# A change to a kernel

A Trainium2 kernel in raw Bass. Each change is traced through the code before it is run; then its result is given, and at the end why.

## The inputs

From the reference program:

~~~python
D_MODEL = 1024
BATCH = 1
SEQ = 1024
DEPTH = 1
HEAD_DIM = 64
N_HEADS = 8
N_KV_HEADS = 2
GQA_GROUP = N_HEADS // N_KV_HEADS
ATTN_WIDTH = N_HEADS * HEAD_DIM
KV_WIDTH = N_KV_HEADS * HEAD_DIM
POOL_WIDTH = D_MODEL // 2
POOL_WINDOWS = (2, 4, 8, 16)
N_POOL_GROUPS = len(POOL_WINDOWS)
POOL_GROUP_DIM = POOL_WIDTH // N_POOL_GROUPS
MAX_POOL_WINDOW = max(POOL_WINDOWS)
IN_WIDTH = ATTN_WIDTH + 2 * KV_WIDTH + POOL_WIDTH
MIX_WIDTH = ATTN_WIDTH + POOL_WIDTH
WINDOW = 128
BLOCK = 128
ROT_DIM = HEAD_DIM // 4
ROPE_THETA = 500000.0
D_FF = 4 * D_MODEL
N_MOD = 6
EPS = 1e-6
MAX_START = 1024
kernel_name = "hybrid_swa_sink_pool_adaln_block"
_drawn_inputs = setup_inputs
def setup_inputs(seed: int = 0) -> dict:
    key = jax.random.key(seed)
    ks = jax.random.split(key, 20)
    f32 = jnp.float32
    nrm = lambda k, shape, s: jax.random.normal(k, shape, f32) * s
    x = nrm(ks[0], (BATCH, SEQ, D_MODEL), 1.0)
    c = nrm(ks[1], (BATCH, D_MODEL), 1.0)
    start = jax.random.randint(ks[2], (BATCH, 1), 0, MAX_START, dtype=jnp.int32)
    positions = (start + jnp.arange(SEQ, dtype=jnp.int32)[None, :]).astype(jnp.int32)
    return {
        "x": x,
        "c": c,
        "positions": positions,
        "w_ada": nrm(ks[3], (DEPTH, D_MODEL, N_MOD * D_MODEL), 0.5 * D_MODEL ** -0.5),
        "b_ada": nrm(ks[4], (DEPTH, N_MOD * D_MODEL), 0.01),
        "norm1_g": 1.0 + nrm(ks[5], (DEPTH, D_MODEL), 0.05),
        "w_in": nrm(ks[6], (DEPTH, D_MODEL, IN_WIDTH), D_MODEL ** -0.5),
        "q_norm_g": 1.0 + nrm(ks[7], (DEPTH, HEAD_DIM), 0.05),
        "k_norm_g": 1.0 + nrm(ks[8], (DEPTH, HEAD_DIM), 0.05),
        "attn_sinks": nrm(ks[9], (DEPTH, N_HEADS), 0.5),
        "pool_w": nrm(ks[10], (DEPTH, N_POOL_GROUPS, POOL_GROUP_DIM, POOL_GROUP_DIM), POOL_GROUP_DIM ** -0.5),
        "pool_scale": 1.0 + nrm(ks[11], (DEPTH, POOL_WIDTH), 0.1),
        "w_o": nrm(ks[12], (DEPTH, MIX_WIDTH, D_MODEL), MIX_WIDTH ** -0.5),
        "norm2_g": 1.0 + nrm(ks[13], (DEPTH, D_MODEL), 0.05),
        "w_mlp_in": nrm(ks[14], (DEPTH, D_MODEL, D_FF), D_MODEL ** -0.5),
        "w_mlp_out": nrm(ks[15], (DEPTH, D_FF, D_MODEL), D_FF ** -0.5),
    }
def setup_inputs(seed=0):
    import zlib
    import numpy as np
    out = dict(_drawn_inputs(seed))
    spreads = {}
    factors = {'b_ada': 3.505,
     'norm1_g': 5.162,
     'q_norm_g': 8.0,
     'k_norm_g': 8.0,
     'attn_sinks': 200.0,
     'pool_scale': 2.726,
     'norm2_g': 7.256}
    for name, (base, spread) in spreads.items():
        noise = np.random.default_rng([zlib.crc32(name.encode()), seed]).standard_normal(out[name].shape)
        drawn = base * np.exp(spread * noise) if base else spread * noise
        out[name] = __import__('jax').numpy.asarray(drawn.astype(out[name].dtype))
    for name, factor in factors.items():
        out[name] = (out[name] * factor).astype(out[name].dtype)
    return out
~~~

## The kernel

This version passes the check below. Parts that the changes do not touch are left out, as marked.

~~~python
from contextlib import ExitStack
import concourse.bass as bass
import numpy as np
from concourse import mybir
P = 128
F32 = mybir.dt.float32
F32R = mybir.dt.float32r
BF16 = mybir.dt.bfloat16
I32 = mybir.dt.int32
ALU = mybir.AluOpType
ACT = mybir.ActivationFunctionType
AX_X = mybir.AxisListType.X
HEAD_DIM = 64
# ... lines 14 to 22 left out
SH1, SC1, G1, SH2, SC2, G2 = range(6)
# ... lines 24 to 33 left out
def build(nc, x, c, positions, w_ada, b_ada, norm1_g, w_in, q_norm_g, k_norm_g, attn_sinks,
          pool_w, pool_scale, w_o, norm2_g, w_mlp_in, w_mlp_out, out):
    S, D = x.shape[1], x.shape[2]
    IN = w_in.shape[2]
    FF = w_mlp_in.shape[2]
    NH = attn_sinks.shape[1]
    PW = pool_scale.shape[1]
    AW = NH * HEAD_DIM
    KVW = (IN - AW - PW) // 2
    NKV = KVW // HEAD_DIM
    G = NH // NKV
    NP = pool_w.shape[1]
    NT = S // P
    KD = D // P
    NBLK = FF // FB
    NK = KD // 2
# ... lines 50 to 52 left out
    QKV = AW + 2 * KVW
    SCALE = HEAD_DIM ** -0.5
# ... lines 55 to 62 left out
    with ExitStack() as ctx:
        def sem(name):
            return ctx.enter_context(nc.semaphore(name))
        def sb(name, shape, dt=F32):
            return ctx.enter_context(nc.sbuf_tensor(name, shape, dt))
        KB = 1024
        def over(name, shape, at, dt=F32):
            with ExitStack() as hold:
                if at:
                    hold.enter_context(nc.sbuf_tensor(name + "_below", [P, at // 4], F32))
                return hold.enter_context(nc.sbuf_tensor(name, shape, dt))
        ident = sb("ident", [P, P])
        ones = sb("ones", [P, P])
        small = sb("small", [P, 256])
        cols = sb("cols", [P, 72])
        a1, b1, a2, b2 = (small[:, 8 * j:8 * j + 8] for j in range(4))
        silu = small[:, 32:40]
        ctmp = small[:, 40:48]
# ... lines 81 to 86 left out
        sink = small[:, 100:108]
        nsink = small[:, 108:116]
# ... lines 89 to 95 left out
        AT_SLOTS, AT_RAW, AT_ACC, AT_R, AT_H, AT_TOP = 0, 32 * KB, 48 * KB, 52 * KB, 132 * KB, 196 * KB
        slots = over("slots", [P, NT, D], AT_SLOTS)
        raw = over("raw", [P, RING, 1024], AT_RAW)
        acc = over("acc", [P, D], AT_ACC)
        with ExitStack() as mix_ctx:
            mix_ctx.enter_context(nc.sbuf_tensor("below_mix", [P, AT_R // 4], F32))
            def mb(name, shape, dt=F32):
                return mix_ctx.enter_context(nc.sbuf_tensor(name, shape, dt))
            wih = mb("w_in_hi", [P, KD, IN], F32R)
            wil = mb("w_in_lo", [P, KD, IN], F32R)
            xh = mb("xh", [P, 2, D])
            hTh = mb("hT_hi", [P, KD, P], F32R)
# ... lines 108 to 118 left out
            poolw = mb("pool_w", [P, NP, P])
# ... lines 120 to 122 left out
            gqk = mb("gqk", [P, 2, HEAD_DIM])
# ... lines 124 to 139 left out
        TL = over("t_sums_lo", [P, 3, NK, HS], AT_SLOTS, F32R)
        TH = over("t_sums_hi", [P, 3, NK, HS], AT_R + 36 * KB, F32R)
# ... lines 142 to 159 left out
        psum = ctx.enter_context(nc.psum_tensor("psum", [P, 8, 512], F32))
        windows = psum[:, 1:3, 0:2 * BAND].rearrange("p b (g s) -> p b g s", s=BAND)
        def bank(j):
            return psum[:, j, :]
        def banks(j):
            return psum[:, j:j + 2, :].rearrange("p b n -> p (b n)")
# ... lines 166 to 168 left out
        stream += [("wqkv", k) for k in range(KD)]
# ... lines 170 to 176 left out
        place = {piece: n for n, piece in enumerate(stream)}
        assert EARLY % WIDE == RING and (len(stream) - EARLY) % RING == 0
# ... lines 179 to 184 stand in the diff
            if n < EARLY:
                return n % WIDE, n // WIDE + 1, n - WIDE
            m = n - EARLY
            return m % RING, EARLY_USE + m // RING + 1, n - RING
        def piece_at(n):
# ... lines 190 to 196 stand in the diff
        cols_ready = sem("cols_ready")
        exp_c = sem("exp_c")
# ... lines 199 to 201 left out
        poolw_ready = sem("poolw_ready")
        posf_ready = sem("posf_ready")
        mask_ready = sem("mask_ready")
        mod_summed = sem("mod_summed")
        job_summed = sem("job_summed")
        g1_in = sem("g1_in")
        mod_turned = sem("mod_turned")
        sc1_turned = sem("sc1_turned")
        mod_taken = sem("mod_taken")
        wu_hi, wu_lo = sem("wu_hi"), sem("wu_lo")
        wqkv_hi, wqkv_lo = sem("wqkv_hi"), sem("wqkv_lo")
        wo_hi = sem("wo_hi")
# ... lines 214 to 220 stand in the diff
        q_done, kv_done = sem("q_done"), sem("kv_done")
        q_squared, kv_squared, qk_sums, qk_root = sem("q_squared"), sem("kv_squared"), sem("qk_sums"), sem("qk_root")
# ... lines 223 to 273 left out
        DOWN = ("P1", "P6", "P2", "P7", "P5", "P4", "P3")
# ... lines 275 to 329 left out
        def op2_made(eng, n):
            if n in POOL_STEPS:
                eng.wait_ge(op2_lo_pool, POOL_STEPS.index(n) + 1)
            else:
                eng.wait_ge(op2_lo_dve, n + 1 - sum(m < n for m in POOL_STEPS))
        class Chain:
            def __init__(self, eng, s, base=0):
                self.eng, self.s, self.n, self.base = eng, s, 0, base
            def step(self, ins):
                ins.then_inc(self.s, 1)
                self.n += 1
            def wait(self):
                self.eng.wait_ge(self.s, self.base + self.n)
        def x2_part(i):
            return 0 if i < 4 else 1 if i < 7 else 2
        def landed(eng, piece):
            n = place[piece]
            buf, use, _ = buffer_of(n)
            eng.wait_ge(raw_in[buf], 16 * use)
            return piece_at(n)
        def wo_lo_made(eng, k):
            if k in WO_DVE:
                eng.wait_ge(wo_lo_dve, WO_DVE.index(k) + 1)
            else:
                eng.wait_ge(wo_lo_pool, WO_POOL.index(k) + 1)
        def freed(eng, n):
            before = buffer_of(n)[2]
# ... lines 357 to 364 stand in the diff
                eng.wait_ge(x2_ready, k + 1)
            elif kind == "wo":
                wo_lo_made(eng, k)
            else:
                eng.wait_ge({"wu": wu_lo, "wqkv": wqkv_lo}[kind], k + 1)
        def source(kind, k):
            if kind == "wu":
                return win[:, 2 * k:2 * k + 2, QKV:IN]
            if kind == "wqkv":
                return win[:, k, 0:QKV]
# ... lines 375 to 390 left out
        rows = pr[:, 0, :, :].rearrange("p h n -> p (h n)")[:, 0:P]
        posi = pr[:, 1, :, :].rearrange("p h n -> p (h n)")[:, 0:P].bitcast(I32)
        scale_row = pr[:, 1, :, :].rearrange("p h n -> p (h n)")[:, 512:1024]
        cin = small[:, 192:200]
        acc_sc = squares[:, :]
# ... lines 396 to 398 left out
        def _(sp):
            def load(n):
                kind, k = stream[n]
                freed(sp, n)
                sp.dma_start(target(kind, piece_at(n)), source(kind, k)).then_inc(raw_in[buffer_of(n)[0]], 16)
            def load_x(t):
                if t >= 2:
                    sp.wait_ge(h_lo, 2 * (t - 1))
                sp.dma_start(xh[:, t % 2, :], x_rows[t * P:(t + 1) * P, :]).then_inc(x_in[t % 2], 16)
            sp.dma_start(cin, c[0].rearrange("(p k) -> p k", k=KD)).then_inc(c_in, 16)
            first_job = place[("sh2", 0)]
            for n in range(first_job):
# ... lines 411 to 418 stand in the diff
                        load(first_job + 4 * t + j)
            def keep_x2(i):
                sp.wait_ge(x2_ready, i + 1)
                sp.dma_start(x2_scr[i], slots[:, i, :]).then_inc(x2_kept[x2_part(i)], 16)
            for n in range(place[("wo", 0)], len(stream)):
                kind, k = stream[n]
                if (kind, k) == ("wo", 4):
                    sp.wait_ge(kv_done, NT)
                    sp.dma_start(g1b[:, :], b_ada[:, G1 * D:G1 * D + D].to_broadcast([P, D])).then_inc(g1_in, 16)
# ... lines 428 to 543 left out
            sp.wait_ge(out_quad[2], 64)
        @block.scalar
# ... lines 546 to 560 stand in the diff
                    act.wait_ge(x_squared, t)
                nc.scalar.activation(junk, xh[:, t % 2, :], ACT.Square,
                                     accum_out=ssx[:, t:t + 1]).then_inc(x_squared, 1)
            def scale_x(t):
# ... lines 565 to 591 stand in the diff
                    act.wait_ge(pv_done, 2 * i + kv - 1)
                for blk in range(1 if i == 0 else 2):
                    nc.scalar.copy(pTh[:, kv, blk, :, :].rearrange("p h q -> p (h q)"), bank(4 + blk)).then_inc(pT_hi, 1)
            def shift_attn(i, kv):
# ... lines 596 to 598 left out
                for e in range(2):
                    ins = nc.scalar.copy(dst[64 * e:64 * e + 64, 2 * kv:2 * kv + 2, :],
                                         o[64 - 64 * e:128 - 64 * e, :, e, :])
                ins.then_inc(attn_shifted, 1)
            def exps(i, kv):
                act.wait_ge(max_ready, 2 * i + kv + 1)
                w = P if i == 0 else 2 * P
                for h in range(G):
                    hh = kv * G + h
                    nc.scalar.activation(pr[:, kv, h, 0:w], pr[:, kv, h, 0:w], ACT.Exp,
                                         bias=negm[:, hh:hh + 1], scale=SCALE, accum_out=den[:, hh:hh + 1])
                nc.scalar.activation(es[:, kv * G:kv * G + G], earg[:, kv * G:kv * G + G], ACT.Exp).then_inc(exped, 1)
            def hi_qk(i):
# ... lines 612 to 618 left out
                nc.scalar.copy(kT[:, :, 0, i % 2, :],
                               psum[:, 2, 0:NKV * P].rearrange("p (g n) -> p g n", g=NKV)).then_inc(qk_hi, 1)
            def keep_pout(i):
                act.wait_ge(pout_done, i + 1)
                nc.scalar.copy(slots[:, i, D - PW:D], bank(7)).then_inc(pout_kept, 1)
            def hi_wo(k):
                a = landed(act, ("wo", k))
                nc.scalar.copy(woh[:, k, :], a).then_inc(wo_hi, 1)
            def hi_mix(i, h):
# ... lines 628 to 633 left out
                nc.scalar.copy(mTh[:, 4 * h:4 * h + 4, :],
                               slots[:, i, 512 * h:512 * h + 512].rearrange("p (k n) -> p k n", n=P)).then_inc(mix_hi, 1)
            for t in range(NT):
# ... lines 637 to 639 left out
                if t >= 2:
                    act.wait_ge(band_done, t - 1)
# ... lines 642 to 654 stand in the diff
                    act.wait_ge(qk_sums, t)
                nc.scalar.activation(squares[:, 0:AW], bank(6), ACT.Square).then_inc(q_squared, 1)
# ... lines 657 to 659 left out
                nc.scalar.activation(squares[:, AW:AW + KVW], psum[:, 3, 0:KVW], ACT.Square).then_inc(kv_squared, 1)
                if t >= 4:
                    act.wait_ge(pv_done, 2 * (t - 2))
                nc.scalar.copy(vv[:, t % 4, :, 0, :],
                               psum[:, 3, KVW:2 * KVW].rearrange("p (g d) -> p g d", g=NKV)).then_inc(v_hi, 1)
                if t == NT - 1:
                    hi_mix(0, 0)
                if t >= 2:
# ... lines 668 to 674 stand in the diff
                act.wait_ge(x_squared, min(t + 2, NT))
                nc.scalar.copy(pooledT[:, :].rearrange("p (b g s) -> p b g s", b=2, s=P),
# ... lines 677 to 696 left out
            def scale_x2(i):
                act.wait_ge(x2_root, i + 1)
                nc.scalar.activation(hx[:, :], slots[:, i, :], ACT.Copy, scale=r2[:, i:i + 1]).then_inc(x2_scaled, 1)
# ... lines 700 to 702 left out
            def make_h2_half(i):
                act.wait_ge(x2_turned, 2 * i + 2)
                for j in range(4):
                    k = NK + j
                    ins = nc.scalar.activation(h2F[:, i, 1, k, :], x2T_bank(i, 1)[:, j * P:(j + 1) * P], ACT.Identity,
                                               bias=b2[:, k:k + 1], scale=a2[:, k:k + 1])
# ... lines 709 to 870 left out
            for b in range(HEAD, NBLK):
                last = b + 1 == NBLK
# ... lines 873 to 891 left out
            for n in range(5, STEPS):
                hi_step(n)
                if n == NBLK + 4:
                    for j in range(4):
                        act.wait_ge(tile_done, 4 * (NBLK - 1) + j + 1)
                        nc.scalar.copy(yR[:, j, :], bank(j)).then_inc(y_first, 1)
        @block.vector
        def _(dve):
            own_d = Chain(dve, own["dve"])
            v = nc.vector
            v.memset(ones[:, :], 1.0).then_inc(ident_made, 1)
            dve.wait_ge(exp_c, 1)
            own_d.step(v.tensor_scalar(ctmp, ctmp, 1.0, None, ALU.add))
# ... lines 905 to 912 stand in the diff
                    v.tensor_scalar(target_acc, a, silu[:, 0:1], None, ALU.mult).then_inc(done, 1)
                else:
                    v.scalar_tensor_tensor(out=target_acc, in0=a, scalar=silu[:, k:k + 1], in1=target_acc,
                                           op0=ALU.mult, op1=ALU.add).then_inc(done, 1)
            def angles():
# ... lines 918 to 924 left out
                own_d.wait()
                own_d.step(v.tensor_scalar(a1_, a0, float(1 / (2 * np.pi)), ROUND_MAGIC, ALU.mult, ALU.add))
                own_d.wait()
                own_d.step(v.tensor_scalar(a2_, a1_, -ROUND_MAGIC, None, ALU.add))
                own_d.wait()
                for part in (TWO_PI_1, TWO_PI_2, TWO_PI_3):
                    own_d.step(v.scalar_tensor_tensor(out=a0, in0=a2_, scalar=-part, in1=a0, op0=ALU.mult, op1=ALU.add))
                    own_d.wait()
                own_d.step(v.tensor_scalar(a0, a0, PI_LIMIT, -PI_LIMIT, ALU.min, ALU.max))
                own_d.wait()
                own_d.step(v.tensor_scalar(a3, a0, -1.0, None, ALU.mult))
                own_d.wait()
# ... lines 937 to 1004 stand in the diff
                    dve.wait_ge(pT_hi, p_blocks(i, kv, blk))
                    v.tensor_tensor(pTl[:, kv, blk, :, :].rearrange("p h q -> p (h q)"), bank(4 + blk),
                                    pTh[:, kv, blk, :, :].rearrange("p h q -> p (h q)").bitcast(F32),
                                    ALU.subtract).then_inc(pT_lo, 1)
            def add_attn(i, kv):
                dve.wait_ge(attn_shifted, 2 * i + kv + 1)
                o = attn_bank(i, kv).rearrange("p (m e q) -> p m e q", e=2, q=P)
                for e in range(2):
                    r = slice(64 * e, 64 * e + 64)
# ... lines 1014 to 1061 left out
            def add_carry(t):
                dve.wait_ge(pooled_kept, t + 1)
                c4 = carry[:, :, :].rearrange("p (b g) s -> p b g s", b=2)
                if t >= 1:
                    head = pooledT[:, :].rearrange("p (b g s) -> p b g s", b=2, s=P)[:, :, :, 0:MAX_WINDOW]
                    dve.wait_ge(carry_kept, t)
                    v.tensor_tensor(head, head, c4, ALU.add).then_inc(carry_added, 1)
                    dve.wait_ge(carry_added, t)
                v.tensor_copy(c4, windows[:, :, :, P:BAND]).then_inc(carry_kept, 1)
            def add_job_pieces(pieces):
                for n in pieces:
# ... lines 1073 to 1079 stand in the diff
            for t in range(NT):
                if t >= 2:
                    maxes(t - 2, 0)
# ... lines 1083 to 1089 stand in the diff
                    own_d.wait()
                    if t == 4:
                        own_d.step(v.scalar_tensor_tensor(out=a2, in0=a2, scalar=1.0, in1=cols[:, 56:64],
                                                          op0=ALU.add, op1=ALU.mult))
                        own_d.wait()
# ... lines 1095 to 1111 left out
                v.tensor_reduce(ssq, squares[:, 0:AW + KVW]
                                .rearrange("p (h d) -> p h d", d=HEAD_DIM), AX_X, ALU.add).then_inc(qk_sums, 1)
# ... lines 1114 to 1127 left out
                v.tensor_tensor(qkn[:, 0:NH, :], bank(6).rearrange("p (h d) -> p h d", d=HEAD_DIM),
                                bcast(rq[:, 0:NH], 2, HEAD_DIM), ALU.mult).then_inc(q_normed, 1)
# ... lines 1130 to 1142 left out
            def make_h2_half(i):
                dve.wait_ge(x2_turned, 2 * i + 1)
                for k in range(NK):
                    ins = v.tensor_scalar(h2F[:, i, 1, k, :], x2T_bank(i, 0)[:, k * P:(k + 1) * P],
                                          a2[:, k:k + 1], b2[:, k:k + 1], ALU.mult, ALU.add)
                ins.then_inc(h2_half[0], 1)
            def make_x2(i):
                dve.wait_ge(wo_used, 2 * i + 2)
                v.tensor_tensor(slots[:, i, :], banks(1 if i % 2 else 6), g1b[:, :], ALU.mult).then_inc(x2_gated, 1)
                a = landed(dve, ("x", i))
                dve.wait_ge(x2_gated, i + 1)
# ... lines 1154 to 1160 stand in the diff
                if k == 0:
                    v.tensor_scalar(acc[:, :], g2in[:, :], silu[:, 0:1], None, ALU.mult).then_inc(job_summed, 1)
                else:
# ... lines 1164 to 1170 stand in the diff
            maxes(NT - 2, 0)
            lo_wo(2)
# ... lines 1173 to 1176 left out
            lo_wo(4)
            lo_qk(NT - 1)
# ... lines 1179 to 1185 stand in the diff
            dve.wait_ge(mod_taken, 4)
            make_x2(0)
# ... lines 1188 to 1208 left out
            def sum_pair(j):
# ... lines 1210 to 1215 left out
                at = slice(j * P, (j + 1) * P)
# ... lines 1217 to 1368 left out
            def gather(n):
                name, first = DOWN[n], 4 * (n % 2)
# ... lines 1371 to 1408 left out
            for j in range(4):
                y_done("E", j)
                v.tensor_tensor(yU[:, j, :], yU[:, j, :], g2b[:, HS:D], ALU.mult).then_inc(y_mixed, 1)
# ... lines 1412 to 1414 left out
            for j in range(4):
                dve.wait_ge(tile_done, 4 * (STEPS - LAST) + LAST * (j + 1))
                y_done("Ex", j)
                v.tensor_tensor(yU[:, j, :], bank(j), yU[:, j, :], ALU.add).then_inc(y_mixed, 1)
        @block.gpsimd
        def _(pool):
# ... lines 1421 to 1423 left out
            own_p.wait()
            g.affine_select(out=ident[:, :], in_=ident[:, :], compare_op=ALU.not_equal, fill=1.0, base=0,
# ... lines 1426 to 1436 stand in the diff
                                       pattern=[[1, P]], channel_multiplier=-1))
            own_p.step(g.affine_select(out=mask[:, P:2 * P], in_=mask[:, P:2 * P], compare_op=ALU.is_ge, fill=MASKED, base=0,
                                       pattern=[[-1, P]], channel_multiplier=1))
            own_p.wait()
            g.tensor_copy(mask[:, 2 * P:3 * P], mask[:, 0:P]).then_inc(mask_ready, 1)
            def band_of(i, cut, base):
                w, n = POOL_WINDOWS[i], cut.shape[1]
                own_p.step(g.affine_select(out=cut, in_=cut, compare_op=ALU.is_ge, fill=0.0, base=base,
                                           pattern=[[1, n]], channel_multiplier=-1))
                own_p.wait()
                own_p.step(g.affine_select(out=cut, in_=cut, compare_op=ALU.is_ge, fill=0.0, base=w - 1 - base,
                                           pattern=[[-1, n]], channel_multiplier=1))
                own_p.wait()
# ... lines 1450 to 1454 left out
            own_p.wait()
            for i, w in enumerate(POOL_WINDOWS):
                for s in range(w - 1):
                    own_p.step(g.memset(band[:, i, s:s + 1], float(np.float32(1.0) / np.float32(s + 1))))
                own_p.wait()
                band_of(i, band[:, i, 0:P], 0)
                own_p.step(less_token(i, P))
                own_p.wait()
                own_p.step(g.memset(band[:, i, P:BAND], 1.0 / w))
                own_p.wait()
# ... lines 1465 to 1468 left out
            def normalise(i, kv):
                pool.wait_ge(den_ready, 2 * i + kv + 1)
                w = P if i == 0 else 2 * P
                r = slice(kv * G, kv * G + G)
                g.tensor_tensor(pr[:, kv, :, 0:w], pr[:, kv, :, 0:w], bcast(rden[:, r], 2, w), ALU.mult).then_inc(normed, 1)
            def root(dst, src, n, done):
                own_p.step(g.tensor_scalar(dst, src, 1.0 / n, EPS, ALU.mult, ALU.add))
                own_p.wait()
                g.tensor_tensor(dst, dst, mhalf[:, 0:dst.shape[1]], ALU.pow).then_inc(done, 1)
            def root_x(t):
# ... lines 1479 to 1486 stand in the diff
                                ALU.subtract).then_inc(wo_lo_pool, 1)
# ... lines 1488 to 1494 stand in the diff
                pool.wait_ge(qk_sums, t + 1)
                if t >= 1:
                    pool.wait_ge(k_normed, t)
                root(rq, ssq, HEAD_DIM, qk_root)
# ... lines 1499 to 1501 left out
                own_p.step(g.tensor_tensor(qkn[:, 0:NH, :], qkn[:, 0:NH, :], bcast(gqk[:, 0, :], 1, NH), ALU.mult))
                own_p.step(g.tensor_tensor(qkn[:, NH:NHD, :], qkn[:, NH:NHD, :], bcast(gqk[:, 1, :], 1, 2 * NKV), ALU.mult))
                own_p.wait()
# ... lines 1505 to 1510 left out
                own_p.wait()
                own_p.step(g.tensor_tensor(part[:, :, 0, :], rot[:, 0, :, 0, :], rot[:, 0, :, 1, :], ALU.subtract))
                g.tensor_tensor(part[:, :, 1, :], rot[:, 1, :, 0, :], rot[:, 1, :, 1, :], ALU.add).then_inc(qk_roped, 1)
                if t == 0:
                    pool.wait_ge(band_done, 1)
                    for i, w in enumerate(POOL_WINDOWS):
                        own_p.step(g.memset(band[:, i, 0:w], 1.0 / w))
                        own_p.wait()
# ... lines 1519 to 1597 left out
        def _(pe):
            mm = nc.tensor.matmul
# ... lines 1600 to 1605 left out
            def turn_x(t):
                pe.wait_ge(x_scaled, t + 1)
                for k in range(KD):
                    ins = tr(banks(6 if t == 0 else 1)[:, k * P:(k + 1) * P], xh[:, t % 2, k * P:(k + 1) * P])
                ins.then_inc(x_turned, 1)
            def keep_clock(n):
                for _ in range(n):
                    mm(psum[:, 5, 0:P], ident[:, :], ident[:, :], start=True, stop=True)
            def turn_sums(o, sums):
                for k in range(o.shape[1] // P):
                    ins = tr(o[:, k * P:(k + 1) * P], sums[:, k * P:(k + 1) * P])
                return ins
# ... lines 1618 to 1667 left out
            def pool_out(i):
                if i == 0:
                    pe.wait_ge(poolw_ready, 1)
# ... lines 1671 to 1681 left out
            def turn_qk(i):
                pe.wait_ge(qk_roped, i + 1)
                pe.wait_ge(carry_kept, i + 1)
                for m in range(NH // 2):
                    tr(bank(1)[:, m * P:(m + 1) * P], qkn[:, 2 * m:2 * m + 2, :].rearrange("p h d -> p (h d)"))
                for e in range(NKV):
                    ins = tr(psum[:, 2, e * P:(e + 1) * P], qkn[:, NH + 2 * e:NH + 2 * e + 2, :].rearrange("p h d -> p (h d)"))
                ins.then_inc(qk_turned, 1)
            def pool_windows(t):
                pe.wait_ge(u_kept, t + 1)
# ... lines 1692 to 1717 stand in the diff
                    pe.wait_ge(job_summed, 4 * t)
                    pe.wait_ge(carry_kept, t)
                    turn_sums(banks(1), acc).then_inc(mod_turned, 1)
                if t >= 2:
                    score(t - 2, 1)
                if t in (2, 4):
                    pe.wait_ge(mod_taken, t // 2 + 1)
# ... lines 1725 to 1728 left out
                project(bank(6), 0, AW, t).then_inc(q_done, 1)
# ... lines 1730 to 1737 left out
                project(psum[:, 3, 0:2 * KVW], AW, QKV, t).then_inc(kv_done, 1)
# ... lines 1739 to 1843 left out
            def up_product(b, name):
# ... lines 1845 to 1864 left out
                for k in range(NK):
                    if name in ("P5", "P6", "P4"):
                        x = {"P5": 0, "P6": 1, "P4": 2}[name]
                        h, l, to = TH[:, x, k, :], TL[:, x, k, :], bank(o)
                    else:
                        i, kk = {"P1": (0, k), "P2": (0, NK + k), "P3": (NK, NK + k), "P7": (NK, k)}[name]
                        h, l = h2T[:, i:i + 4, 0, kk, :], h2T[:, i:i + 4, 1, kk, :]
                        to = bank(o).rearrange("p (i s) -> p i s", s=P)
# ... lines 1873 to 1907 left out
            for b in range(HEAD, NBLK):
                for name in UP_NEXT:
                    up_product(b, name)
                    n = b - HEAD - KD - 1
                    if n in (0, 1) and name == "P6":
                        at = 3 if b % 2 else 7
# ... lines 1914 to 1916 left out
            def down_tile(n, j):
                name, p, f = step_name(n), n // NBLK, n % NBLK
                first = 4 * (p % 2)
# ... lines 1920 to 1933 left out
                cut = slice(j * P, (j + 1) * P)
# ... lines 1935 to 1958 left out
~~~

## The check

Each version is built for the chip and then run in the instruction-level simulator with its race detector on. The run must end, and the outputs must be finite and agree with the reference within bounds. A version can fail by a data race, a semaphore race, a deadlock, NaN or inf, wrong values, a read of memory that it has not written, or a refusal by the build. The simulator fills memory that was never written with NaN and refuses most reads of bytes that still belong to an earlier tile.

## Change 1, to the kernel above

~~~diff
--- before.py
+++ after.py
@@ -179,6 +179,7 @@
         EARLY_USE = EARLY // WIDE + 1
         MLP_USE = EARLY_USE + (len(stream) - 4 - EARLY) // RING
         WO_POOL, WO_DVE = (0, 5, 6), (1, 2, 3, 4, 7)
+        SC1_DVE = 6
         adaln_jobs = ("sh2", "sc2", "g1", "g2")
         mod_of = {"sh1": SH1, "sc1": SC1, "g1": G1, "sh2": SH2, "sc2": SC2, "g2": G2}
         def buffer_of(n):
@@ -190,7 +191,9 @@
             s = buffer_of(n)[0]
             return raw[:, s, :] if s < RING else slots[:, s - RING, :]
         raw_in = [sem(f"raw_in{s}") for s in range(WIDE)]
-        c_in, params_in = sem("c_in"), sem("params_in")
+        c_in, rows_in, params_in = sem("c_in"), sem("rows_in"), sem("params_in")
+        silu_ready = sem("silu_ready")
+        sh1_used, sc1_used = sem("sh1_used"), sem("sc1_used")
         x_in = [sem("x_in0"), sem("x_in1")]
         ident_made = sem("ident_made")
         rows_turned = sem("rows_turned")
@@ -214,7 +217,8 @@
         wo_lo_pool, wo_lo_dve = sem("wo_lo_pool"), sem("wo_lo_dve")
         x_squared, x_root, x_scaled = sem("x_squared"), sem("x_root"), sem("x_scaled")
         x_turned = sem("x_turned")
-        h_made, h_hi, h_lo = sem("h_made"), sem("h_hi"), sem("h_lo")
+        a1_ready = sem("a1_ready")
+        h_half, h_hi, h_lo = [sem("h_half0"), sem("h_half1")], sem("h_hi"), sem("h_lo")
         u_done, u_kept = sem("u_done"), sem("u_kept")
         band_done, pooled_kept, pout_done, pout_kept = sem("band_done"), sem("pooled_kept"), sem("pout_done"), sem("pout_kept")
         carry_added, carry_kept = sem("carry_added"), sem("carry_kept")
@@ -357,8 +361,14 @@
             if before < 0:
                 return
             kind, k = stream[before]
-            if kind in ("sh1", "sc1"):
-                eng.wait_ge(mod_summed, k + 1 + (KD if kind == "sc1" else 0) + (kind == "sc1" and k == KD - 1))
+            if kind == "sh1":
+                eng.wait_ge(sh1_used, k + 1)
+            elif kind == "sc1" and k < SC1_DVE:
+                eng.wait_ge(mod_summed, k + 1)
+            elif kind == "sc1" and k < KD - 1:
+                eng.wait_ge(sc1_used, k + 1 - SC1_DVE)
+            elif kind == "sc1":
+                eng.wait_ge(sc1_turned, 2)
             elif kind in adaln_jobs:
                 eng.wait_ge(job_summed, KD * adaln_jobs.index(kind) + k + 1)
             elif kind == "x":
@@ -411,8 +421,15 @@
                 load(n)
                 if n == 7:
                     load_x(0)
+                if n == place[("wqkv", 3)]:
+                    load_x(1)
+            sp.dma_start(scale_row, pool_scale.to_broadcast([P, PW])).then_inc(params_in, 16)
+            sp.dma_start(poolw[:, :, :], pool_w[0].rearrange("g c d -> c g d")).then_inc(params_in, 16)
+            sp.dma_start(gqk[:, 0, :], q_norm_g.to_broadcast([P, HEAD_DIM])).then_inc(params_in, 16)
+            sp.dma_start(gqk[:, 1, :], k_norm_g.to_broadcast([P, HEAD_DIM])).then_inc(params_in, 16)
+            sp.dma_start(sink, attn_sinks.to_broadcast([P, NH])).then_inc(params_in, 16)
             for t in range(NT):
-                if t + 1 < NT:
+                if 1 <= t and t + 1 < NT:
                     load_x(t + 1)
                 if t < 6:
                     for j in range(4):
@@ -546,15 +563,10 @@
         def _(act):
             act.wait_ge(c_in, 16)
             nc.scalar.activation(ctmp, cin, ACT.Exp, scale=-1.0).then_inc(exp_c, 1)
-            act.dma_start(rows[0:48, :], b_ada[0].rearrange("(j p) -> j p", p=P)).then_inc(params_in, 16)
-            act.dma_start(rows[48:56, :], norm1_g[0].rearrange("(j p) -> j p", p=P)).then_inc(params_in, 16)
-            act.dma_start(rows[56:64, :], norm2_g[0].rearrange("(j p) -> j p", p=P)).then_inc(params_in, 16)
-            act.dma_start(posi[64:72, :], positions[0].rearrange("(j p) -> j p", p=P)).then_inc(params_in, 16)
-            act.dma_start(scale_row, pool_scale.to_broadcast([P, PW])).then_inc(params_in, 16)
-            act.dma_start(poolw[:, :, :], pool_w[0].rearrange("g c d -> c g d")).then_inc(params_in, 16)
-            act.dma_start(gqk[:, 0, :], q_norm_g.to_broadcast([P, HEAD_DIM])).then_inc(params_in, 16)
-            act.dma_start(gqk[:, 1, :], k_norm_g.to_broadcast([P, HEAD_DIM])).then_inc(params_in, 16)
-            act.dma_start(sink, attn_sinks.to_broadcast([P, NH])).then_inc(params_in, 16)
+            act.dma_start(rows[0:48, :], b_ada[0].rearrange("(j p) -> j p", p=P)).then_inc(rows_in, 16)
+            act.dma_start(rows[48:56, :], norm1_g[0].rearrange("(j p) -> j p", p=P)).then_inc(rows_in, 16)
+            act.dma_start(rows[56:64, :], norm2_g[0].rearrange("(j p) -> j p", p=P)).then_inc(rows_in, 16)
+            act.dma_start(posi[64:72, :], positions[0].rearrange("(j p) -> j p", p=P)).then_inc(rows_in, 16)
             def square_x(t):
                 act.wait_ge(x_in[t % 2], 16 * (t // 2 + 1))
                 if t >= 1:
@@ -565,27 +577,41 @@
                 act.wait_ge(x_root, t + 1)
                 nc.scalar.activation(xh[:, t % 2, :], xh[:, t % 2, :], ACT.Copy,
                                      scale=rx[:, t:t + 1]).then_inc(x_scaled, 1)
-            def hi_h(t):
+            def make_h_half():
+                act.wait_ge(a1_ready, 2)
+                act.wait_ge(x_turned, 1)
+                for k in range(NK, KD):
+                    ins = nc.scalar.activation(xh[:, 0, k * P:(k + 1) * P], banks(6)[:, k * P:(k + 1) * P],
+                                               ACT.Identity, bias=b1[:, k:k + 1], scale=a1[:, k:k + 1])
+                ins.then_inc(h_half[1], 1)
+            def hi_h(t, h):
                 if t >= 1:
                     act.wait_ge(kv_done, t)
-                for h in range(2):
-                    if t == 0 and h == 1:
-                        hi_wu(3)
-                    act.wait_ge(h_made, 2 * t + h + 1)
-                    nc.scalar.copy(hTh[:, 4 * h:4 * h + 4, :], xh[:, t % 2, 512 * h:512 * h + 512]
-                                   .rearrange("p (k n) -> p k n", n=P)).then_inc(h_hi, 1)
+                act.wait_ge(h_half[h], t + 1)
+                nc.scalar.copy(hTh[:, 4 * h:4 * h + 4, :], xh[:, t % 2, 512 * h:512 * h + 512]
+                               .rearrange("p (k n) -> p k n", n=P)).then_inc(h_hi, 1)
             def hi_wu(j):
                 a = landed(act, ("wu", j))
                 nc.scalar.copy(wih[:, 2 * j:2 * j + 2, QKV:IN], a.rearrange("p (k n) -> p k n", k=2)).then_inc(wu_hi, 1)
+            def hi_wqkv(k):
+                a = landed(act, ("wqkv", k))
+                nc.scalar.copy(wih[:, k, 0:QKV], a[:, 0:QKV]).then_inc(wqkv_hi, 1)
             square_x(0)
             scale_x(0)
             hi_wu(0)
+            make_h_half()
+            hi_h(0, 0)
             hi_wu(1)
+            hi_h(0, 1)
             hi_wu(2)
-            hi_h(0)
-            for k in range(KD):
-                a = landed(act, ("wqkv", k))
-                nc.scalar.copy(wih[:, k, 0:QKV], a[:, 0:QKV]).then_inc(wqkv_hi, 1)
+            hi_wu(3)
+            for k in range(5):
+                hi_wqkv(k)
+            square_x(1)
+            hi_wqkv(5)
+            hi_wqkv(6)
+            scale_x(1)
+            hi_wqkv(7)
             def hi_pT(i, kv):
                 act.wait_ge(p_turned, 2 * i + kv + 1)
                 if i >= 1:
@@ -642,13 +668,13 @@
                 nc.scalar.copy(usb[:, t % 2, :], bank(0)).then_inc(u_kept, 1)
                 if t >= 1:
                     keep_pout(t - 1)
-                if t + 1 < NT:
+                if 1 <= t and t + 1 < NT:
                     square_x(t + 1)
                 if t >= 1:
                     hi_qk(t - 1)
                 if t >= 2:
                     exps(t - 2, 1)
-                if t + 1 < NT:
+                if 1 <= t and t + 1 < NT:
                     scale_x(t + 1)
                 act.wait_ge(q_done, t + 1)
                 if t >= 1:
@@ -668,7 +694,8 @@
                     hi_pT(t - 2, 1)
                     shift_attn(t - 2, 0)
                 if t + 1 < NT:
-                    hi_h(t + 1)
+                    hi_h(t + 1, 0)
+                    hi_h(t + 1, 1)
                 else:
                     hi_wo(0)
                 act.wait_ge(band_done, t + 1)
@@ -905,8 +932,8 @@
             own_d.wait()
             own_d.step(v.reciprocal(ctmp, ctmp))
             own_d.wait()
-            own_d.step(v.tensor_tensor(silu, cin, ctmp, ALU.mult))
-            own_d.wait()
+            v.tensor_tensor(silu, cin, ctmp, ALU.mult).then_inc(silu_ready, 1)
+            dve.wait_ge(silu_ready, 1)
             def add_piece(target_acc, piece, k, done):
                 a = landed(dve, piece)
                 if k == 0:
@@ -937,68 +964,66 @@
                 own_d.step(v.tensor_tensor(a3, a3, a0, ALU.max))
                 own_d.wait()
                 v.tensor_scalar(a1_, a3, -1.0, float(np.pi / 2), ALU.mult, ALU.add).then_inc(angles_ready, 1)
-            for n in range(2 * KD):
-                if n >= 1:
-                    dve.wait_ge(mod_summed, n)
-                if n < KD:
-                    add_piece(acc[:, :], ("sh1", n), n, mod_summed)
-                elif n < 2 * KD - 1:
-                    add_piece(acc_sc, ("sc1", n - KD), n - KD, mod_summed)
-                else:
-                    a = landed(dve, ("sc1", KD - 1))
-                    for h in range(2):
-                        cut = slice(512 * h, 512 * h + 512)
-                        v.scalar_tensor_tensor(out=acc_sc[:, cut], in0=a[:, cut], scalar=silu[:, KD - 1:KD],
-                                               in1=acc_sc[:, cut], op0=ALU.mult, op1=ALU.add).then_inc(mod_summed, 1)
-                if n == KD:
-                    dve.wait_ge(params_in, 16 * 9)
-                    v.tensor_copy(rows[64:72, :], posi[64:72, :]).then_inc(posf_ready, 1)
-                    own_d.step(v.tensor_scalar(nsink, sink, -1.0, None, ALU.mult))
-                    v.tensor_tensor(poolw[:, :, :].rearrange("p g d -> p (g d)"),
-                                    poolw[:, :, :].rearrange("p g d -> p (g d)"), scale_row, ALU.mult).then_inc(poolw_ready, 1)
-                if n == KD + 2:
+            dve.wait_ge(rows_in, 16 * 4)
+            v.tensor_copy(rows[64:72, :], posi[64:72, :]).then_inc(posf_ready, 1)
+            for k in range(SC1_DVE):
+                if k >= 1:
+                    dve.wait_ge(mod_summed, k)
+                add_piece(acc_sc, ("sc1", k), k, mod_summed)
+                if k == SC1_DVE - 2:
                     dve.wait_ge(rows_turned, 1)
                     v.tensor_copy(cols[:, :], psum[:, 4, 0:72]).then_inc(cols_ready, 1)
-                if n == 2 * KD - 4:
-                    dve.wait_ge(cols_ready, 1)
-                    dve.wait_ge(mod_turned, 1)
-                    v.tensor_reduce(b1, banks(0).rearrange("p (k n) -> p k n", n=P), AX_X, ALU.add).then_inc(mod_taken, 1)
-                    dve.wait_ge(mod_taken, 1)
-                    own_d.step(v.tensor_tensor(b1, b1, cols[:, 8 * SH1:8 * SH1 + 8], ALU.add))
+            dve.wait_ge(cols_ready, 1)
+            dve.wait_ge(sh1_used, KD)
+            v.tensor_tensor(b1, psum[:, 1, 0:KD], cols[:, 8 * SH1:8 * SH1 + 8], ALU.add).then_inc(mod_taken, 1)
             def scale_1(h):
                 c4 = slice(4 * h, 4 * h + 4)
                 dve.wait_ge(sc1_turned, h + 1)
-                own_d.step(v.tensor_reduce(a1[:, c4], bank(2 + h).rearrange("p (k n) -> p k n", n=P), AX_X, ALU.add))
-                own_d.wait()
-                own_d.step(v.tensor_tensor(a1[:, c4], a1[:, c4],
+                own_d.step(v.tensor_tensor(a1[:, c4], psum[:, 2, c4],
                                            cols[:, 8 * SC1 + 4 * h:8 * SC1 + 4 * h + 4], ALU.add))
                 own_d.wait()
-                own_d.step(v.scalar_tensor_tensor(out=a1[:, c4], in0=a1[:, c4], scalar=1.0,
-                                                  in1=cols[:, 48 + 4 * h:52 + 4 * h], op0=ALU.add, op1=ALU.mult))
-                own_d.wait()
+                v.scalar_tensor_tensor(out=a1[:, c4], in0=a1[:, c4], scalar=1.0, in1=cols[:, 48 + 4 * h:52 + 4 * h],
+                                       op0=ALU.add, op1=ALU.mult).then_inc(a1_ready, 1)
             def make_h(t, h):
                 if h == 0:
                     dve.wait_ge(x_turned, t + 1)
+                if t == 0:
+                    dve.wait_ge(a1_ready, 1)
+                    dve.wait_ge(mod_taken, 1)
                 for k in range(4 * h, 4 * h + 4):
                     ins = v.tensor_scalar(xh[:, t % 2, k * P:(k + 1) * P], banks(6 if t == 0 else 1)[:, k * P:(k + 1) * P],
                                           a1[:, k:k + 1], b1[:, k:k + 1], ALU.mult, ALU.add)
-                ins.then_inc(h_made, 1)
+                ins.then_inc(h_half[h], 1)
             def lo_h(t, h):
                 dve.wait_ge(h_hi, 2 * t + h + 1)
                 v.tensor_tensor(hTl[:, 4 * h:4 * h + 4, :],
                                 xh[:, t % 2, 512 * h:512 * h + 512].rearrange("p (k n) -> p k n", n=P),
                                 hTh[:, 4 * h:4 * h + 4, :].bitcast(F32), ALU.subtract).then_inc(h_lo, 1)
-            scale_1(0)
-            make_h(0, 0)
-            scale_1(1)
-            lo_h(0, 0)
-            make_h(0, 1)
-            lo_h(0, 1)
-            for k in range(KD):
+            def lo_wu(j):
+                a = landed(dve, ("wu", j))
+                dve.wait_ge(wu_hi, j + 1)
+                v.tensor_tensor(wil[:, 2 * j:2 * j + 2, QKV:IN], a.rearrange("p (k n) -> p k n", k=2),
+                                wih[:, 2 * j:2 * j + 2, QKV:IN].bitcast(F32), ALU.subtract).then_inc(wu_lo, 1)
+            def lo_wqkv(k):
                 a = landed(dve, ("wqkv", k))
                 dve.wait_ge(wqkv_hi, k + 1)
                 v.tensor_tensor(wil[:, k, 0:QKV], a[:, 0:QKV], wih[:, k, 0:QKV].bitcast(F32), ALU.subtract).then_inc(wqkv_lo, 1)
+            scale_1(0)
+            scale_1(1)
+            make_h(0, 0)
+            lo_wu(0)
+            lo_h(0, 0)
+            lo_wu(1)
+            lo_h(0, 1)
+            lo_wu(2)
+            lo_wu(3)
+            for k in range(KD):
+                lo_wqkv(k)
             angles()
+            dve.wait_ge(params_in, 16 * 5)
+            own_d.step(v.tensor_scalar(nsink, sink, -1.0, None, ALU.mult))
+            v.tensor_tensor(poolw[:, :, :].rearrange("p g d -> p (g d)"),
+                            poolw[:, :, :].rearrange("p g d -> p (g d)"), scale_row, ALU.mult).then_inc(poolw_ready, 1)
             def lo_pT(i, kv):
                 nb = 1 if i == 0 else 2
                 for blk in range(nb):
@@ -1073,7 +1098,7 @@
                     if n >= 1:
                         dve.wait_ge(job_summed, n)
                     if n in (8, 16):
-                        dve.wait_ge(mod_turned, n // 8 + 1)
+                        dve.wait_ge(mod_turned, n // 8)
                     add_piece(acc[:, :], (adaln_jobs[n // 8], n % 8), n % 8, job_summed)
             early_pieces = ([], range(2, 5), range(7, 8), range(10, 12), range(14, 16), range(18, 20), range(22, 24), [])
             late_pieces = (range(0, 2), range(5, 7), range(8, 10), range(12, 14), range(16, 18), range(20, 22), [], [])
@@ -1083,7 +1108,7 @@
                 add_job_pieces(early_pieces[t])
                 if t in (2, 4):
                     dst, m = (b2, SH2) if t == 2 else (a2, SC2)
-                    dve.wait_ge(mod_turned, t // 2 + 1)
+                    dve.wait_ge(mod_turned, t // 2)
                     v.tensor_reduce(dst, banks(1).rearrange("p (k n) -> p k n", n=P), AX_X, ALU.add).then_inc(mod_taken, 1)
                     dve.wait_ge(mod_taken, t // 2 + 1)
                     own_d.step(v.tensor_tensor(dst, dst, cols[:, 8 * m:8 * m + 8], ALU.add))
@@ -1154,7 +1179,7 @@
                 v.tensor_tensor(slots[:, i, :], slots[:, i, :], a, ALU.add).then_inc(x2_ready, 1)
             def add_g2(k):
                 if k == 0:
-                    dve.wait_ge(mod_turned, 4)
+                    dve.wait_ge(mod_turned, 3)
                 else:
                     dve.wait_ge(job_summed, 24 + k)
                 dve.wait_ge(g2_in, 16 * (k + 1))
@@ -1164,7 +1189,7 @@
                     v.scalar_tensor_tensor(out=acc[:, :], in0=g2in[:, :], scalar=silu[:, k:k + 1], in1=acc[:, :],
                                            op0=ALU.mult, op1=ALU.add).then_inc(job_summed, 1)
             def keep_g2(n, at):
-                dve.wait_ge(mod_turned, 5 + n)
+                dve.wait_ge(mod_turned, 4 + n)
                 dve.wait_ge(g2_in, 16 * (KD + 1))
                 v.tensor_tensor(g2b[:, HS * n:HS * n + HS], bank(at), g2in[:, HS * n:HS * n + HS],
                                 ALU.add).then_inc(mod_taken, 1)
@@ -1179,7 +1204,7 @@
             dens(NT - 2, 1)
             lo_pT(NT - 2, 0)
             lo_wo(7)
-            dve.wait_ge(mod_turned, 4)
+            dve.wait_ge(mod_turned, 3)
             dve.wait_ge(g1_in, 16)
             v.tensor_tensor(g1b[:, :], banks(1), g1b[:, :], ALU.add).then_inc(mod_taken, 1)
             lo_mix(1, 0)
@@ -1426,11 +1451,6 @@
                             pattern=[[-1, P]], channel_multiplier=1).then_inc(ident_made, 1)
             own_p.step(g.memset(mhalf, -0.5))
             pool.wait_ge(ident_made, 2)
-            def lo_wu(j):
-                a = landed(pool, ("wu", j))
-                pool.wait_ge(wu_hi, j + 1)
-                g.tensor_tensor(wil[:, 2 * j:2 * j + 2, QKV:IN], a.rearrange("p (k n) -> p k n", k=2),
-                                wih[:, 2 * j:2 * j + 2, QKV:IN].bitcast(F32), ALU.subtract).then_inc(wu_lo, 1)
             own_p.step(g.memset(mask[:, 0:2 * P], 0.0))
             own_p.wait()
             own_p.step(g.affine_select(out=mask[:, 0:P], in_=mask[:, 0:P], compare_op=ALU.is_gt, fill=MASKED, base=0,
@@ -1479,8 +1499,7 @@
                 pool.wait_ge(x_squared, t + 1)
                 root(rx[:, t:t + 1], ssx[:, t:t + 1], D, x_root)
             root_x(0)
-            for j in range(KD // 2):
-                lo_wu(j)
+            root_x(1)
             def lo_wo(k):
                 pool.wait_ge(wo_hi, k + 1)
                 g.tensor_tensor(wol[:, k, :], piece_at(place[("wo", k)]), woh[:, k, :].bitcast(F32),
@@ -1488,7 +1507,7 @@
             for t in range(NT):
                 if t >= 2:
                     normalise(t - 2, 0)
-                if t + 1 < NT:
+                if 1 <= t and t + 1 < NT:
                     root_x(t + 1)
                 if t >= 2:
                     normalise(t - 2, 1)
@@ -1692,26 +1711,43 @@
                 if t < 2:
                     pe.wait_ge(consts_made, t + 1)
                 if t + 1 < NT:
-                    pe.wait_ge(h_made, 2 * (t + 2))
+                    for h in range(2):
+                        pe.wait_ge(h_half[h], t + 2)
                 else:
                     pe.wait_ge(qk_lo, t)
                 for j in range(NP):
                     ins = mm(windows[:, j // 2, j % 2, :], usb[:, t % 2, j * P:(j + 1) * P], band[:, j, :],
                              start=True, stop=True)
                 ins.then_inc(band_done, 1)
+            def column_sum(to, n, a, by, first, last):
+                return mm(to[:, n:n + 1], a[:, n * P:(n + 1) * P], by, start=first and n == 0, stop=last,
+                          skip_group_check=True)
+            shift, scale = psum[:, 1, 0:KD], psum[:, 2, 0:KD]
             pe.wait_ge(ident_made, 2)
-            turn_x(0)
-            pe.wait_ge(params_in, 16 * 9)
+            pe.wait_ge(silu_ready, 1)
+            for k in range(KD):
+                a = landed(pe, ("sh1", k))
+                for n in range(KD):
+                    ins = column_sum(shift, n, a, silu[:, k:k + 1], k == 0, k == KD - 1)
+                ins.then_inc(sh1_used, 1)
             pe.wait_ge(posf_ready, 1)
             tr(psum[:, 4, 0:72], rows[0:72, :], 72).then_inc(rows_turned, 1)
-            pe.wait_ge(mod_summed, KD)
-            turn_sums(banks(0), acc).then_inc(mod_turned, 1)
-            pe.wait_ge(mod_summed, 2 * KD - 3)
+            turn_x(0)
+            pe.wait_ge(mod_summed, SC1_DVE - 3)
             keep_clock(10)
+            a = landed(pe, ("sc1", SC1_DVE))
+            for n in range(KD):
+                ins = column_sum(scale, n, a, silu[:, SC1_DVE:SC1_DVE + 1], True, False)
+            ins.then_inc(sc1_used, 1)
+            pe.wait_ge(mod_summed, SC1_DVE)
+            for n in range(KD):
+                column_sum(scale, n, acc_sc, ones[:, 0:1], False, False)
+            a = landed(pe, ("sc1", KD - 1))
             for h in range(2):
-                pe.wait_ge(mod_summed, 2 * KD + h)
-                turn_sums(bank(2 + h), acc_sc[:, 512 * h:512 * h + 512]).then_inc(sc1_turned, 1)
-            keep_clock(14)
+                for n in range(4 * h, 4 * h + 4):
+                    ins = column_sum(scale, n, a, silu[:, KD - 1:KD], False, True)
+                ins.then_inc(sc1_turned, 1)
+            keep_clock(8)
             for t in range(NT):
                 project_u(t)
                 if t in (2, 4):
~~~

### Trace

1. Hunks, in order.
 - `SC1_DVE = 6` is new.
 - New semaphores: `rows_in`, `silu_ready`, `sh1_used`, `sc1_used`, `a1_ready`, and `h_half[0..1]` in place of `h_made`.
 - `freed`: sh1 buffers wait on `sh1_used`; sc1 buffers wait on `mod_summed` (k<6), `sc1_used` (k=6) or `sc1_turned` 2 (k=7).
 - SP: `load_x(1)` moves to the wqkv 3 load, and five parameter DMAs come after the early loads.
 - ACT: four row DMAs on `rows_in`; `make_h_half` reads bank 7; `hi_h` is split by half; `square_x(1)` and `scale_x(1)` move earlier.
 - DVE: sums only sc1 0..5 into `acc_sc`; takes b1 from bank 1 and a1 from bank 2; takes over `lo_wu`; scales poolw after `angles`.
 - `mod_turned` waits drop by one.
 - Pool: loses `lo_wu`, and `root_x(1)` moves earlier.
 - PE: `column_sum` matmuls into bank 1 (shift) and bank 2 (scale).

2. Buffer frees. sh1 k is read only by PE, whose eighth matmul of each k raises `sh1_used`, so `k + 1` is right for k=0, 4 and 7. For sc1, k=0..5 match `mod_summed` 1..6. k=6 needs `sc1_used` 7-6=1, and it is raised once. k=7 needs `sc1_turned` 2, after both halves have read `a`. The counts agree.

3. Removed params wait on PE. `rows` is now covered by DVE's `dve.wait_ge(rows_in, 16 * 4)` followed by `posf_ready`, and PE waits on that before `tr(psum[:, 4, 0:72], ...)`. Four DMAs of 16 give 64. `params_in` has five DMAs, and DVE waits for the full 80 before it reads `sink`, `poolw` and `scale_row`. Pool reads `gqk` after `qk_sums`, which DVE raises later than that wait. That closes.

4. Is the column sum the same value? `mm(to[:, n:n+1], a[:, n*P:(n+1)*P], by)` gives, on partition d, the sum over p of a[p, n·128+d]·silu[p,k]. The old path summed on DVE, transposed and reduced to that same element. For scale, piece 6, then `acc_sc` times `ones` (pieces 0..5), then piece 7 cover all eight.

5. Do the start flags lose anything? In bank 1, start is true only at k=0, n=0. The Trainium skill's PSUM page says that such a matmul clears the bits of the whole 2 KiB bank on the written quadrants. M=128 covers all four, so n=1..7 overwrite at k=0, and k=1..7 accumulate. In bank 2 the single start is at piece 6, n=0, and the later groups add. Output is fp32 in PSUM and both operands are in SBUF, which is legal. Whether the builder takes `skip_group_check` in other calls is in left-out lines; nothing printed argues against it.

6. Who orders `silu` and `acc_sc` for PE? `pe.wait_ge(silu_ready, 1)` stands before the first use, and `pe.wait_ge(mod_summed, SC1_DVE)` (value 6) before `acc_sc`. Both close.

7. Bank 1: PE writes shift eight times over. DVE waits `sh1_used` KD=8 and then reads `psum[:, 1, 0:KD]`. After sh1, PE writes bank 4 (tr), banks 6 and 7 (`turn_x(0)`), bank 5 (`keep_clock`) and bank 2 (scale). No PE write to bank 1 is printed before `project_u(0)`, so the b1 read has its bank alone.

8. Bank 2: can DVE read it while PE still writes it? The PE lines are:
 `for h in range(2): for n in range(4*h, 4*h+4): ins = column_sum(scale, n, ...)` then `ins.then_inc(sc1_turned, 1)`.
 With h=0, n=0..3 write psum[:, 2, 0:4], and n=3 raises `sc1_turned` to 1. With h=1, n=4..7 write psum[:, 2, 4:8] straight afterwards, since the landed wait for piece 7 was already taken before the loop.
 DVE `scale_1(0)` has `dve.wait_ge(sc1_turned, h + 1)`, a wait for 1, and then `v.tensor_tensor(a1[:, c4], psum[:, 2, c4], ...)`, which reads columns 0..3 of bank 2 on all 128 partitions.
 The bytes are disjoint, but the bank and all four quadrants are the same.

9. Is there any line that keeps h=1 behind that read, or the read behind h=1? PE has no wait inside the h loop. DVE's last waits before the read are `cols_ready` 1, `sh1_used` 8 and `sc1_turned` 1, none of which implies n=4..7. The removed code put the halves in `bank(2 + h)`, so half 0 was read from bank 2 while bank 3 was being written; that separation is gone. The PSUM page says that a TensorE write and a VectorE read on one bank and quadrant at once raise a collision, at disjoint columns too, and that PSUM must be guarded by bank and quadrant. The two accesses are unordered.

10. `scale_1(1)` waits for `sc1_turned` 2, after which PE writes only bank 5 in `keep_clock(8)`. Only the first half is exposed.

11. h halves at t=0: ACT waits `a1_ready` 2 and `x_turned` 1, and reads bank 7; DVE `make_h(0, 0)` reads bank 6. `h_half[1]` is raised by ACT for t=0 and by DVE afterwards. DVE reaches its raise only after `h_hi` 2, which ACT gives after waiting `h_half[1]` 1, so no wait has two possible sources. DVE's later reads of a1[:, 4:8] are covered through that same `h_hi` 2.

12. Deadlock check. ACT: hi_wu(0), make_h_half, hi_h(0,0), hi_wu(1), hi_h(0,1). DVE: make_h(0,0), lo_wu(0), lo_h(0,0), lo_wu(1), lo_h(0,1). Each wait of one list on a step of the other has its source earlier there. DVE's `rows_turned` wait after sc1 4 needs PE past sh1 and `posf_ready`, which was raised before the sc1 loop. Pool's `root_x(1)` waits for `x_squared` 2, from ACT after wqkv 4, whose work does not wait on Pool beyond `root_x(0)`. No cycle is seen.

13. `mod_turned` now counts t=2 as 1 and t=4 as 2; the g1 wait 3 and g2 waits `4 + n` shift alike. `mod_taken` still counts b1 as 1. The location of `junk`, written earlier by `square_x(1)`, is left out, so it carries no weight here.

14. Weighing: the sums, flags and counts hold. The fault met first is in bank 2, where the DVE read of `scale_1(0)` and PE's four matmuls of h=1 have no order. It is there on every schedule, as a missing edge. The forecast is a PSUM bank conflict reported by the race detector.

Verdict before the run: it fails with a data race (chance of passing: 10 in 100).

### Result

The version failed with a data race.

~~~text
PsumBankConflict: PSUM bank conflict (core 0): DVE READ(psum) and the earlier PE WRITE(psum) both use PSUM bank 2, partitions 0-31, and nothing orders them: the earlier instruction is PE instruction #107 and engine DVE is only synchronized with PE instructions through #103.
Prior Instruction I-5615 :  PE Matmult out=[dt.float32@psum_set+1031:[[4096, 128], [1, 1]]] in=[dt.float32@small_set+39:[[256, 128], [1, 1]], dt.float32@raw_set+3968:[[4096, 128], [1, 128]]] start_tensor_calc=False stop_tensor_calc=True tile_size=(128, 128) tile_position=(0, 0)  update:S[sc1_turned]++1
Current Instruction I-2848 : DVE TensorTensor wait:S[sc1_turned]>=1 out=[dt.float32@small_set:[[256, 128], [1, 4]]] in=[dt.float32@psum_set+1024:[[4096, 128], [1, 4]], dt.float32@cols_set+8:[[72, 128], [1, 4]]] op=AluOpType.add  update:S[own_dve]++1
~~~

## Trying a fix

Steps 8 and 9 found this: PE #107 is the n=7 `column_sum` (offset 1031, column 7 of bank 2), while `scale_1(0)` waits for `sc1_turned` 1 and so covers PE only through #103. Both reads need `sc1_turned` 2, since all eight sums now share bank 2.

~~~diff
--- before.py
+++ after.py
@@ -979,5 +979,5 @@
             def scale_1(h):
                 c4 = slice(4 * h, 4 * h + 4)
-                dve.wait_ge(sc1_turned, h + 1)
+                dve.wait_ge(sc1_turned, 2)
                 own_d.step(v.tensor_tensor(a1[:, c4], psum[:, 2, c4],
                                            cols[:, 8 * SC1 + 4 * h:8 * SC1 + 4 * h + 4], ALU.add))
~~~

The second `sc1_turned` increment rides on n=7, the last PE write to bank 2 before `keep_clock(8)`, which uses bank 5. PE reaches it without needing `scale_1`, so no cycle arises. The next printed write to bank 2, `turn_x(1)`, follows `x_scaled` 2, which ACT gives after `a1_ready` 2. What remains is a hidden fault: the early `square_x(1)` writes `junk`, whose place is left out. Chance of passing: 83 in 100.

The patched version passed the check.

The pass confirms the missing edge: both calls of `scale_1` now wait for all eight sums. It cures the fault in the simulator; the patched version was not run on a chip. The price is the overlap of `scale_1(0)` with the second half's matmuls, which the removed `bank(2 + h)` layout allowed. Putting half 1 in bank 3, with its own start, could have kept it. The hidden fault that the try named at `junk` was a guess at left-out lines, and no fault showed there.

## Why change 1 failed

The rule is from the Trainium skill's PSUM page: a TensorE write and a VectorE read must be kept apart by bank and quadrant, and disjoint columns do not help. Before the change the halves lay in `bank(2 + h)`, so a wait for `h + 1` was enough for each.

On a chip an overlap could raise `PSUM_COLLISION` and spoil the read (not run), so the harm is not the checker's alone.

The trace in hindsight. The forecast was right, and steps 8 and 9 decided it. The patched version keeps all of the change and alters one wait, so its pass settles for the checker the point about `junk` that step 13 left open. It also shows that the builder takes `skip_group_check=True` in these calls, which step 5 could not check in the printed lines, and it runs step 5's single start per bank over eight columns to the end, with outputs within the bounds.

To carry over. When partial results that are handed over by a semaphore count are moved from two PSUM banks into one, check that each write the producer makes after the first increment to a bank and quadrant that the consumer reads is ordered against that read, disjoint columns or not.
